# A change to a kernel

A Trainium2 kernel in raw Bass for eight cores. Each change is traced through the code before it is run; then its result is given, and at the end why.

## The inputs

From the reference program:

~~~python
D_MODEL = 2048
BATCH = 1
SEQ = 8192
DEPTH = 2
MEM_LEN = 256
HEAD_DIM = 128
N_MIX_HEADS = D_MODEL // HEAD_DIM
MEM_HEADS = 4
MEM_W = MEM_HEADS * HEAD_DIM
ATTN_GROUPS = ((128, 1), (512, 4), (2048, 16))
ATTN_HEADS = N_MIX_HEADS - MEM_HEADS
HEADS_PER_GROUP = ATTN_HEADS // len(ATTN_GROUPS)
ATTN_W = ATTN_HEADS * HEAD_DIM
ATTN_OUT_W = HEADS_PER_GROUP * HEAD_DIM
BLK = 128
SGU_GROUPS = ATTN_HEADS
SGU_GROUP_DIM = HEAD_DIM
SGU_W = SGU_GROUPS * SGU_GROUP_DIM
SGU_CHUNK = 128
ROT_DIM = HEAD_DIM // 4
ROPE_THETA = 500000.0
FFN_HIDDEN = ((8 * D_MODEL // 3 + 255) // 256) * 256
NORM_EPS = 1e-6
LN_EPS = 1e-5
NEG_INF = -1e30
kernel_name = 'hybrid_dilated_attn_gmlp_memory_trunk'
def setup_inputs(seed: int = 0) -> dict:
    key = jax.random.key(seed)
    ks = jax.random.split(key, 24)
    n_a = (DEPTH + 1) // 2
    n_b = DEPTH // 2
    def dense(k, shape, fan_in):
        return jax.random.normal(k, shape, jnp.float32) * (fan_in ** -0.5)
    def gain(k, shape):
        return 1.0 + 0.02 * jax.random.normal(k, shape, jnp.float32)
    def small(k, shape):
        return 0.02 * jax.random.normal(k, shape, jnp.float32)
    x = jax.random.normal(ks[0], (BATCH, SEQ, D_MODEL), jnp.float32)
    mem = jax.random.normal(ks[1], (BATCH, MEM_LEN, D_MODEL), jnp.float32)
    offset = jax.random.randint(ks[2], (BATCH, 1), 0, 4096, dtype=jnp.int32)
    positions = offset + jnp.arange(SEQ, dtype=jnp.int32)[None, :]
    return {
        'x': x,
        'mem': mem,
        'positions': positions,
        'mix_norm': gain(ks[3], (DEPTH, D_MODEL)),
        'mem_norm': gain(ks[4], (DEPTH, D_MODEL)),
        'w_mem_kv': dense(ks[5], (DEPTH, D_MODEL, 2 * MEM_W), D_MODEL),
        'ffn_norm': gain(ks[6], (DEPTH, D_MODEL)),
        'w_gate': dense(ks[7], (DEPTH, D_MODEL, FFN_HIDDEN), D_MODEL),
        'w_up': dense(ks[8], (DEPTH, D_MODEL, FFN_HIDDEN), D_MODEL),
        'w_down': dense(ks[9], (DEPTH, FFN_HIDDEN, D_MODEL), FFN_HIDDEN),
        'attn_w_in': dense(ks[10], (n_a, D_MODEL, 3 * ATTN_W + MEM_W), D_MODEL),
        'attn_w_out': dense(ks[11], (n_a, ATTN_OUT_W + MEM_W, D_MODEL), ATTN_OUT_W + MEM_W),
        'sgu_w_in': dense(ks[12], (n_b, D_MODEL, 2 * SGU_W + MEM_W), D_MODEL),
        'sgu_ln_g': gain(ks[13], (n_b, SGU_W)),
        'sgu_ln_b': small(ks[14], (n_b, SGU_W)),
        'sgu_w_spatial': dense(ks[15], (n_b, SGU_GROUPS, SGU_CHUNK, SGU_CHUNK), SGU_CHUNK),
        'sgu_b_spatial': gain(ks[16], (n_b, SGU_GROUPS, SGU_CHUNK)),
        'sgu_w_out': dense(ks[17], (n_b, SGU_W + MEM_W, D_MODEL), SGU_W + MEM_W),
        'final_norm': gain(ks[18], (D_MODEL,)),
    }
~~~

## The kernel

This version passes the check below. Parts that the changes do not touch are left out, as marked.

~~~python
import heapq
import numpy as np
import concourse.bass as bass
import concourse.mybir as mybir
from contextlib import ExitStack
from concourse.bass_utils import run_bass_kernel_spmd
F32 = mybir.dt.float32
BF16 = mybir.dt.bfloat16
F16 = mybir.dt.float16
I32 = mybir.dt.int32
AF = mybir.ActivationFunctionType
ALU = mybir.AluOpType
NCORES = 8
TOK = 1024
DM = 2048
FF = 5632
HALO = 2688
EPS = 1e-6
LN_EPS = 1e-5
KB = 1024
# ... lines 21 to 23 left out
class Op:
    __slots__ = ("eng", "ins", "wr", "dur", "deps", "raw", "prio", "slot", "cnt", "pos", "start",
                 "end", "cons", "after", "follow", "nd", "lat", "tbl", "waits", "sig", "clk", "ready")
class Prog:
# ... lines 28 to 45 left out
        o.eng, o.dur, o.slot, o.lat, o.tbl = eng, dur, slot, lat, tbl
# ... lines 47 to 80 left out
        o.after = list(after)
# ... lines 82 to 87 left out
    def schedule(self):
# ... lines 89 to 94 left out
                d.cons.append(o)
        free = {e: 0.0 for e in ENGS}
        fut = {e: [] for e in ENGS}
        rdy = {e: [] for e in ENGS}
# ... lines 99 to 105 stand in the diff
                seq += 1
        glob = []
        while True:
            best = None
            for e in ENGS:
                if rdy[e]:
                    t = free[e]
                elif fut[e]:
# ... lines 114 to 116 left out
                if best is None or t < best[0]:
                    best = (t, e)
            if best is None:
                break
            t, e = best
            while fut[e] and fut[e][0][0] <= t:
                _, p, s, o = heapq.heappop(fut[e])
                heapq.heappush(rdy[e], (p, s, o))
            _, _, o = heapq.heappop(rdy[e])
            o.start = t
            dur = o.dur
            if o.tbl is not None and o.tbl != curtbl:
# ... lines 129 to 139 stand in the diff
            o.pos = len(order[e])
            order[e].append(o)
            glob.append(o)
            for c in o.follow:
# ... lines 144 to 147 left out
            for c in o.cons:
                c.nd -= 1
                c.ready = max(c.ready, o.end + (0.02 if c.eng == e and o.slot is None else o.lat))
# ... lines 151 to 200 left out
    def build(self):
# ... lines 202 to 211 left out
        with ExitStack() as es:
# ... lines 213 to 216 left out
            def replay(e):
                def body(eng):
                    for o in self.order[e]:
                        for key, d in o.waits:
                            eng.wait_ge(sems[key], 16 * d.cnt if d.slot is not None else cnt[d])
# ... lines 222 to 228 left out
            for name, meth in (("sp", block.sync), ("pe", block.tensor), ("act", block.scalar),
                               ("dve", block.vector), ("pool", block.gpsimd)):
# ... lines 231 to 238 left out
class Buf:
# ... lines 240 to 252 left out
    def r(self, lo=0, hi=None):
        hi = self.n if hi is None else hi
        return ("S", self.off + lo * self.es, self.off + hi * self.es)
    def r3(self, nb, stride, lo, hi):
        return [("S", self.off + (b * stride + lo) * self.es, self.off + (b * stride + hi) * self.es) for b in range(nb)]
XB = [("g3", 0, 512), ("g3", 1, 512), ("g3", 2, 512), ("g3", 3, 512), ("g2", 0, 512), ("g1", 0, 128),
# ... lines 259 to 262 left out
W0_QM = (12, 13)
W0_S = 14
NFF = FF // 128
DGROUPS = [(0, 14), (14, 16), (30, 14)]
# ... lines 267 to 276 left out
def build():
    nc = bass.Bass("TRN2", target_bir_lowering=False)
    P = Prog(nc)
    def din(name, shape, dt=F32):
        return nc.dram_tensor(name, list(shape), dt, kind="ExternalInput").ap()
    xo = din("xo", [TOK, DM])
    xT = din("xT", [128, XOFF[-1]])
    memT_d = din("memT", [128, 4096])
# ... lines 285 to 290 left out
    w0 = din("w0", [26, 128, 4096])
    wo0 = din("wo0", [4, 128, 4096])
    wkv = din("wkv", [8, 128, 4096])
# ... lines 294 to 304 left out
    park = nc.dram_tensor("park", [128, 4 * HALO + 6144], BF16).ap()
    def sb(name, off, nbytes, dt=BF16, arena=None):
        return Buf(nc, name, off, nbytes, dt, arena=arena)
    arenas = [(nc.alloc_sbuf_tensor_at(f"units{i}", [128, n], F16, offset=BASE + lo), lo)
              for i, (lo, n) in enumerate(((0, 24 * KB), (112 * KB, 46 * KB + 384)))]
# ... lines 310 to 313 left out
    hT16 = sb("hT16", 56 * KB, 32 * KB, F16)
    Vh = sb("Vh", 0, 4 * HALO * 2)
    KTh = sb("KTh", 21 * KB, 4 * HALO * 2)
    Vo = sb("Vo", 88 * KB, 24 * KB)
    QK = [sb("QK0", 44 * KB, 12 * KB), sb("QK1", 144 * KB, 12 * KB)]
    tabC = sb("tabC", 198144, 4 * KB, F32)
    tabS = sb("tabS", 198144 + 4 * KB, 4 * KB, F32)
    repC = sb("repC", 182 * KB, 2 * KB, F32)
# ... lines 322 to 335 stand in the diff
    cjunk = sb("cjunk", 203 * KB + 512, 512, F32)
    hTq = sb("hTq", 0, 32 * KB, F16)
    Sq = [sb(f"Sq{i}", (128 + 8 * i) * KB, 8 * KB, F16) for i in range(3)]
    fring = [sb(f"fr{i}", o_ * KB, 8 * KB, F16) for i, o_ in enumerate((112, 184, 120, 192))]
    fT = [sb(f"ft{i}", o_ * KB, 8 * KB, F16) for i, o_ in enumerate((152, 160))]
    fst = [sb(f"fs{i}", 40 * KB + 2048 * i, 2048, F16) for i in range(4)]
    snap = [sb(f"snap{i}", 168 * KB + 2048 * i, 2048, F32) for i in range(6)]
    upb = [sb(f"upb{i}", 180 * KB + 1024 * i, 1024, F16) for i in range(4)]
# ... lines 344 to 350 stand in the diff
    tV = [sb(f"tV{i}", o_ * KB, 4 * KB, F16) for i, o_ in enumerate((200, 184, 188))]
    tU = sb("tU", 40 * KB, 8 * KB, F16)
# ... lines 353 to 360 stand in the diff
    rdm = sb("rdm", 190 * KB, 2048, F32)
    pm = [sb(f"pm{i}", 185 * KB + 1024 * i, 1024) for i in range(2)]
    xnA = [sb(f"xnA{i}", 192 * KB + 4096 * i, 4096, F16) for i in range(2)]
    xnB = [sb("xnB0", 44 * KB, 4096, F16), sb("xnB1", 40 * KB, 4096, F16)]
    rden0 = sb("rden0", 187 * KB, 4096, F32)
    rsb = [sb(f"rsb{i}", int(o_ * KB), 2048, F32) for i, o_ in enumerate((187, 189, 201.5, 106))]
    junkA = sb("junkA", 200 * KB, 3072)
    junkB = [sb("junkB0", 143 * KB, 2048), sb("junkB1", 190 * KB, 2048)]
    masks = sb("masks", 191 * KB, 2432)
# ... lines 370 to 374 left out
    rsm = sb("rsm", o, 1024, F32)
# ... lines 376 to 381 left out
    psall = nc.alloc_psum_tensor("psall", [128, 8, 512], F32)
    def bank(b):
        return psall[:, b, :]
    def bankb(b):
        return psall[:, b, :].bitcast(F16)
    def PB(b):
        return ("P", b)
# ... lines 389 to 398 left out
    def kreg(k):
        return ("K", k)
# ... lines 401 to 405 left out
    def pe(ins, rd, wr, n, cnt=None, **kw):
        c = len(ins) if cnt is None else cnt
        return P.op("pe", ins, rd, wr, c * mmt(n), **kw)
    def act(f, rd, wr, n, tbl=None, **kw):
        return P.op("act", f, rd, wr, actt(n), tbl=tbl, **kw)
    def dve(f, rd, wr, n, acc=1, **kw):
        return P.op("dve", f, rd, wr, dvet(n, acc), **kw)
    def spdma(f, rd, wr, slot, mb, **kw):
        return P.op("sp", f, rd, wr, mb / 0.33, slot=slot, **kw)
    def pooldma(f, rd, wr, slot, mb, **kw):
        return P.op("pool", f, rd, wr, mb / 0.33, slot=slot, **kw)
    class Ring:
# ... lines 418 to 421 left out
        def load(self, src, half=False, at=None):
            if at is None:
                at = self.order[self.n % 4]
                self.n += 1
            key = (at, half)
            if key not in self.bufs:
                self.bufs[key] = sb(f"ring{at}_{int(half)}", at * KB, 8 * KB, F16 if half else BF16)
            self.gen[at] = self.gen.get(at, 0) + 1
            rb = self.bufs[key]
            pooldma(lambda g: g.dma_start(out=rb.ap, in_=src), [], [rb.r()], f"w{at}", 2.1)
            return rb
    R = Ring()
# ... lines 434 to 442 left out
    def interleave(a, b):
        na, nb = len(a), len(b)
        j = 0
        for i, f in enumerate(a):
            f()
            while j < nb and (j + 1) * na <= (i + 1) * nb:
                b[j]()
                j += 1
        while j < nb:
            b[j]()
            j += 1
# ... lines 454 to 462 left out
    def rot_tables():
# ... lines 464 to 466 left out
        for which, dst in ((0, tabS), (1, tabC)):
            src = tang
            if which == 1:
                dve(lambda v: v.tensor_scalar(out=tcm.ap, in0=tang.ap, scalar1=float(np.pi / 2), scalar2=None, op0=ALU.add),
                    [tang.r()], [tcm.r()], 1024)
                src = tcm
# ... lines 473 to 490 left out
    def rot_group(rt, rb_, n, ca, sa, treg, outs, on_act):
        ta, ro = rta.ap[:, 0:n], rt.ap[:, 0:n]
        dve(lambda v: v.stream_shuffle(out=ta, in_=ro, mask=SHUF), [rt.r(0, n)], [rta.r(0, n)], n)
        dve(lambda v: v.tensor_tensor(out=ro, in0=ro, in1=ca, op=ALU.mult), [rt.r(0, n)] + treg, [rt.r(0, n)], n)
        dve(lambda v: v.tensor_tensor(out=ta, in0=ta, in1=sa, op=ALU.mult), [rta.r(0, n)] + treg, [rta.r(0, n)], n)
        dve(lambda v: v.tensor_tensor(out=rb_.ap[:, 0:n], in0=ro, in1=ta, op=ALU.add), [rt.r(0, n), rta.r(0, n)], [rb_.r(0, n)], n)
        for q, (dst, dreg, view) in enumerate(outs):
            src = view(rb_.ap[32 * q:32 * q + 32, 0:n])
            if on_act:
                act(lambda a, dst=dst, src=src: a.copy(out=dst, in_=src), [rb_.r(0, n)], dreg, n)
            else:
                dve(lambda v, dst=dst, src=src: v.tensor_copy(out=dst, in_=src), [rb_.r(0, n)], dreg, n, 4)
    sq_i = [0]
# ... lines 504 to 511 stand in the diff
        else:
            sid, sg, step, base = 2 + own, hT, TOK, own * n
        ri = 3
        if own is None:
            ri = rs_i[0] % 3
            rs_i[0] += 1
        rb = rsb[ri]
        b = nextbank((6, 7))
        def quarter(qd):
            return sg.ap.rearrange("p (k t) -> p k t", t=step)[:, qd * 4:qd * 4 + 4, base:base + n] if own is not None else sg[qd * 4 * n:(qd + 1) * 4 * n]
        def qreg(qd):
            return [sg.r(k * step + base, k * step + base + n) for k in range(qd * 4, qd * 4 + 4)]
        def front(after=(), pre=True):
# ... lines 525 to 533 left out
            for hf in range(2):
                bufs = []
                for qq in range(2):
                    qd = hf * 2 + qq
# ... lines 538 to 573 left out
        def scale(k):
            def f():
                lo = k * step + base
                dst = sg[lo:lo + n]
                do = dst if own is None else hT16[lo:lo + n]
                f_ = lambda v: v.scalar_tensor_tensor(out=do, in0=dst, scalar=gT[g0 + k:g0 + k + 1], in1=rb[0:n], op0=ALU.mult, op1=ALU.mult)
                if own is None:
                    dve(f_, [sg.r(lo, lo + n), rb.r(0, n), gT.r()], [sg.r(lo, lo + n)], n)
                else:
                    dve(f_, [sg.r(lo, lo + n), rb.r(0, n), gT.r()], [sg.r(lo, lo + n)], n)
            return f
        return front, [scale(k) for k in range(16)], sg, rb
    def x_src(bi):
        n = XB[bi][2]
        return lambda qd: xT[:, XOFF[bi] + qd * 4 * n: XOFF[bi] + (qd + 1) * 4 * n]
    TILE0 = {0: 0, 1: 4, 2: 8, 3: 12, 4: 16, 5: 20}
# ... lines 590 to 598 stand in the diff
        return rb
    VPOS = {2: 0, 3: 1, 0: 2, 1: 3}
    def halo_units(bi, hb, rb):
        kind, _, n = XB[bi]
        gi = {"g3": 2, "g2": 1, "g1": 0}[kind]
        units = []
        def vunit(tt):
            def f():
                ws = [weights(("v", gi, h), w0[W0_V[gi][h]]) for h in range(2)]
                b = nextbank(P0B)
                for k0 in range(0, 16, 2):
                    w = ws[k0 // 8]
# ... lines 611 to 646 left out
        for nm, tab, rep in (("C", tabC, repC), ("S", tabS, repS)):
# ... lines 648 to 650 left out
            rr = [kreg("rep%s%d" % (nm, h)) for h in range(4)]
# ... lines 652 to 655 left out
    def own_tile(row, gi, j):
        if gi == 2:
            return strided(row, 8, j, 0, 128)
        if gi == 1:
            r4, bb = j // 2, j % 2
            return strided(row, 4, r4, 128 * bb, 128)
        return row[:, j * 128:(j + 1) * 128]
    def own_v(gi):
        units = []
        def unit(j):
            def f():
                ws = [weights(("v", gi, h), w0[W0_V[gi][h]]) for h in range(2)]
                b = nextbank(P0B)
                for hf in range(2):
                    pe([(lambda t, k=k, hf=hf: t.matmul(
# ... lines 671 to 679 stand in the diff
        units = []
        def kunit(m):
            def f():
                w = weights(("mk", layer, m // 2), wkv[layer * 4 + m // 2])
                b = nextbank(pool)
                c0 = (m % 2) * 128
                pe([(lambda t, k=k: t.matmul(bank(b)[:, 0:256], w[k * 256 + c0:k * 256 + c0 + 128], mT[k * 256:(k + 1) * 256],
                                             start=(k == 0), stop=(k == 15))) for k in range(16)],
                   [w.r(), mT.r(0, 4096)], [PB(b)], 256)
                act(lambda a: a.copy(out=KT[m * 256:(m + 1) * 256], in_=bank(b)[:, 0:256]), [PB(b)],
                    [KT.r(m * 256, (m + 1) * 256)], 256)
            return f
        def vunit(mt):
            def f():
                ws = [weights(("mv", layer, h), wkv[layer * 4 + 2 + h]) for h in range(2)]
                b = nextbank(pool)
                for hf in range(2):
                    pe([(lambda t, k=k, hf=hf: t.matmul(bank(b), mT[(hf * 8 + k) * 256 + mt * 128:(hf * 8 + k) * 256 + mt * 128 + 128],
                                                 ws[hf][k * 512:(k + 1) * 512], start=(hf == 0 and k == 0), stop=(hf == 1 and k == 7)))
                        for k in range(8)], [ws[hf].r(), mT.r(0, 4096)], [PB(b)], 512)
                act(lambda a: a.copy(out=VT[mt * 512:(mt + 1) * 512], in_=bank(b)), [PB(b)],
                    [VT.r(mt * 512, (mt + 1) * 512)], 512)
            return f
        return [kunit(m) for m in range(4)] + [vunit(mt) for mt in range(2)]
    def hA(hf, th):
# ... lines 705 to 719 stand in the diff
            3: (hq3(1, 0), hq3(0, 0), hq3(1, 0), ALU.subtract, hreg(0, 0) + hreg(1, 0), hreg(1, 0)),
            4: (s3[2], hq3(0, 1), s3[1], ALU.subtract, hreg(0, 1) + [sr[1]], [sr[2]])}[which]
        dve(lambda v: v.tensor_tensor(out=out, in0=x, in1=y_, op=op), rd, wr, 2048, 2)
    pc_i = [0]
    sa_i = [0]
# ... lines 725 to 732 stand in the diff
            st["rt"] = rot_take()
        def sums():
            dve(lambda v: v.tensor_tensor(out=T[0:2048], in0=w[1024:3072], in1=w[0:2048], op=ALU.subtract), [w.r(0, 3072)], [T.r(0, 2048)], 2048, 2)
            dve(lambda v: v.tensor_tensor(out=T[2048:3072], in0=w[2048:3072], in1=T[0:1024], op=ALU.subtract),
                [w.r(2048, 3072), T.r(0, 1024)], [T.r(2048, 3072)], 1024, 2)
            dve(lambda v: v.tensor_tensor(out=T[3072:4096], in0=w[3072:4096], in1=T[2048:3072], op=ALU.subtract),
                [w.r(3072, 4096), T.r(2048, 3072)], [T.r(3072, 4096)], 1024, 2)
# ... lines 740 to 757 left out
        def qdst(gi, th, rows):
            row = QK[arg[0] % 2].ap[0:rows, gi * 2 * TOK:gi * 2 * TOK + TOK]
# ... lines 760 to 764 left out
        def target(c, th, rows):
            s, gi = arg
            qk = QK[s % 2]
# ... lines 768 to 774 left out
        def out(c, th, src, sreg, s_):
            if kind == "qm":
                la = (4 + 2 * arg + c) * TOK + th * 512
# ... lines 778 to 783 left out
            if s_ is not None:
                dve(lambda v, src=src: v.tensor_tensor(out=s_.ap, in0=src, in1=s_.ap, op=ALU.add), [sreg, s_.r()], [s_.r()], 512)
                src, sreg = s_.ap, s_.r()
# ... lines 787 to 819 left out
        for gi in range(3):
# ... lines 821 to 823 left out
    def xnorm(bi):
        kind, th, n = XB[bi]
        return norm_T(x_src(bi), n, 0, own=th if kind == "own" else None, halo=None if kind == "own" else bi)
# ... lines 827 to 839 left out
    def run(fs):
        for f in fs:
            f()
    v_, k_ = halo_units(0, n0[2], n0[3])
    run(v_ + k_)
    n2, no0 = xnorm(2), xnorm(6)
    d2 = n2[0]()
    no0[0](after=d2[3:])
    v_, k_ = halo_units(1, n1[2], n1[3])
    interleave(v_ + k_, no0[1])
    n3, no1 = xnorm(3), xnorm(7)
    d3 = n3[0]()
    no1[0](after=d3[3:])
    v_, k_ = halo_units(2, n2[2], n2[3])
# ... lines 854 to 874 stand in the diff
        sl = slice(k * 256, (k + 1) * 256)
# ... lines 876 to 952 stand in the diff
        for mt in range(2):
            sb_ = nextbank(scb)
            p = pt[pt_i[0] % len(pt)]
            pt_i[0] += 1
            pp.append(p)
            pe([lambda t, sb_=sb_, mt=mt: t.matmul(bank(sb_), memKT[m * 256 + mt * 128:m * 256 + mt * 128 + 128], q_ap, start=True, stop=True)],
               [memKT.r(m * 256, m * 256 + 256)] + q_reg, [PB(sb_)], 512)
            act(lambda a, sb_=sb_, p=p: a.activation(out=p.ap, in_=bank(sb_), func=AF.Exp, scale=128 ** -0.5), [PB(sb_)], [p.r()], 512, tbl="exp")
        for mt in range(2):
            pe([lambda t, mt=mt: t.matmul(bank(accb), memV[mt * 512 + m * 128:mt * 512 + m * 128 + 128], pp[mt].ap, start=(mt == 0), stop=(mt == 1)),
                lambda t, mt=mt: t.matmul(bank(denb), ones, pp[mt].ap, start=(mt == 0), stop=(mt == 1))],
               [memV.r(), pp[mt].r(), ON_R], [PB(accb), PB(denb)], 512)
        act(lambda a: a.activation(out=rv, in_=bank(denb), func=AF.Ln), [PB(denb)], [rr], 512, tbl="exp")
        mem_last[0] = act(lambda a: a.activation(out=rv, in_=rv, func=AF.Exp, scale=-1.0), [rr], [rr], 512, tbl="exp")
# ... lines 967 to 979 stand in the diff
        touched = set()
        state = {"prev": None}
        sv, sk = VPOS[s % 2], s % 2
        def kv_h(tile):
            lo, lv = sk * HALO + tile * 128, sv * HALO + tile * 128
# ... lines 985 to 991 stand in the diff
            p = pt[pt_i[0] % 3]
            pt_i[0] += 1
            q = pm[pm_i[0] % 2]
            pm_i[0] += 1
            mm = []
            c = 0
            rdk, rdv = [qk.r(gi * 2 * TOK, (gi * 2 + 2) * TOK)], []
            offs = []
            for (kv, q_ap, nq, pvs) in items:
                so = bank(sb_)[:, c:c + nq]
                if len(q_ap.shape) == 3:
                    so = so.rearrange("p (a b) -> p a b", a=q_ap.shape[1])
                mm.append(lambda t, so=so, kv=kv, q_ap=q_ap: t.matmul(so, kv[0], q_ap, start=True, stop=True))
# ... lines 1005 to 1016 left out
            def pv():
                mm2 = []
                for (kv, q_ap, nq, pvs), off in zip(items, offs):
                    for (h, rhs_of, out_of) in pvs:
# ... lines 1021 to 1023 left out
                        a_, d_ = out_of(half_of(4, h)), out_of(half_of(6, h))
# ... lines 1025 to 1032 left out
        def g1_item(kt):
            kv = kv_h(20) if kt < 0 else kv_o(0, kt)
            qlo, qhi = max(kt, 0), min(kt + 1, 7)
            q_ap = Q[0][:, qlo * 128:(qhi + 1) * 128]
            cuts = [qlo, 4, qhi + 1] if qlo == 3 else [qlo, qhi + 1]
            pvs = []
            for a_, b_ in zip(cuts, cuts[1:]):
                pvs.append((a_ // 4,
                            lambda q, off, a_=a_, b_=b_: q[off + (a_ - qlo) * 128:off + (b_ - qlo) * 128].rearrange("p (j r i) -> p j r i", r=16, i=8),
                            lambda hb, a_=a_, b_=b_: hb.rearrange("p (r j i) -> p j r i", j=4, i=8)[:, a_ % 4:a_ % 4 + b_ - a_]))
            return (kv, q_ap, (qhi - qlo + 1) * 128, pvs)
        def g2_item(r4, kb):
            kv = kv_h(16 + r4) if kb < 0 else kv_o(1, r4 * 2 + kb)
            qlo, qhi = max(kb, 0), min(kb + 1, 1)
            nq = (qhi - qlo + 1) * 128
            pvs = [(q_, lambda q, off, q_=q_: q[off + (q_ - qlo) * 128:off + (q_ - qlo) * 128 + 128].rearrange("p (a i) -> p a i", i=32),
                    lambda hb: hb.rearrange("p (a r i) -> p r a i", a=4, r=4)[:, r4])
                   for q_ in range(qlo, qhi + 1)]
            return (kv, Q[1][:, r4 * 256 + qlo * 128:r4 * 256 + qlo * 128 + nq], nq, pvs)
        def g3_halo(r):
            return (kv_h(r), Q[2][:, r * 64:r * 64 + 64], 64,
                    [(h, lambda q, off, h=h: q[off + h * 32:off + h * 32 + 32], lambda hb: hb[:, r * 32:r * 32 + 32]) for h in range(2)])
        def g3_own(j):
# ... lines 1056 to 1078 stand in the diff
    TORD = (0, 4, 1, 5, 2, 3, 6, 7)
    wso = {}
    for s in range(4):
        if s == 3:
            for j, at in ((0, 112), (2, 120), (1, 32), (3, 40)):
# ... lines 1084 to 1090 stand in the diff
            park_load(s + 2)
        if s < 3:
            qk_units(s + 1)
    def add_x(b, t, j):
        xa = xs[t * DM + j * 512:t * DM + j * 512 + 512]
        xr = xs.r(t * DM + j * 512, t * DM + j * 512 + 512)
        dve(lambda v: v.tensor_tensor(out=xa, in0=bank(b), in1=xa, op=ALU.add), [PB(b), xr], [xr], 512)
    xn_i = [0]
    def sq_part(t, out, lo, hi):
        ms, ms_r = stat()
        act(lambda a: a.activation(out=out[0:hi - lo], in_=xs[t * DM + lo:t * DM + hi], func=AF.Square, scale=ACC, accum_out=ms),
            [xs.r(t * DM + lo, t * DM + hi)], [out.r(0, hi - lo), ms_r], hi - lo)
# ... lines 1103 to 1128 left out
        for _ in range(3):
# ... lines 1130 to 1132 left out
        lo = ((tok // 512 * 2 + k // 8) * 8 + k % 8) * 512 + tok % 512
# ... lines 1134 to 1139 left out
    def norm_tile(xn, t, g0, early, lo, hi=2048):
# ... lines 1141 to 1156 left out
    def quads(c):
# ... lines 1158 to 1162 left out
        def sr(i):
# ... lines 1164 to 1171 left out
    def oproj0(t, j):
# ... lines 1173 to 1176 left out
        for h in range(2):
            ks = ((4, 5, 6, 7, 0, 1, 2), (3,))[h]
# ... lines 1179 to 1205 left out
    def ffn(layer, tiles_done, half_done):
# ... lines 1207 to 1211 left out
        def pump():
            prog = True
            while prog:
                prog = False
                held_ = []
                for e in list(todo_):
                    key, lo, hi, req, fn = e
# ... lines 1219 to 1236 left out
        def load_upto(done):
            while nl[0] < NFF and max([q for q in range(nl[0]) if rslot(q) == rslot(nl[0])], default=-1) <= done:
                rb = bufs[nl[0]] = fring[rslot(nl[0])]
                pooldma(lambda g_, rb=rb, src=wgu[layer * NFF + nl[0]]: g_.dma_start(out=rb.ap, in_=src), [], [rb.r()], f"f{rslot(nl[0])}", 2.1)
                nl[0] += 1
        def tsum(p):
            w, T = bufs[p], fT[p % 2]
# ... lines 1244 to 1253 left out
        def steps(p):
            w, T = bufs[p], fT[p % 2]
# ... lines 1256 to 1266 left out
            def hidden(th, g_src, g_reg, u):
                sg = take(sgb, sg_i)
                act(lambda a: a.activation(out=sg.ap, in_=g_src, func=AF.Silu), [g_reg], [sg.r()], 512, tbl="silu")
                so, sr = sb_[th * 512:th * 512 + 512], sb_.r(th * 512, th * 512 + 512)
# ... lines 1271 to 1304 left out
        U = {(g, tp): (sb(f"u{layer}_{g}_{tp}", int(UPLACE[layer][g][tp][0] * KB), DGROUPS[g][1] * 512, F16, unit_arena(UPLACE[layer][g][tp][0] * KB)),
                       sb(f"v{layer}_{g}_{tp}", int(UPLACE[layer][g][tp][1] * KB), DGROUPS[g][1] * 384, F16, unit_arena(UPLACE[layer][g][tp][1] * KB))) for g in range(3) for tp in range(4)}
        steps_ = [(g, jp) for g in range(3) for jp in range(2)]
        BS = {(n, k): sb(f"b{layer}_{n}_{k}", o_ * KB, DGROUPS[steps_[n][0]][1] * 512, F16) for n in range(6) for k, o_ in zip(BKEYS, BPLACE[layer][n])}
        def uq(u, G, kh, h):
            return [u.r(k * 256 + h * 128, k * 256 + h * 128 + 128) for k in range(kh * G // 2, (kh + 1) * G // 2)]
        def unit_want(g, tp):
            f0, G = DGROUPS[g]
            u, v_ = U[g, tp]
# ... lines 1314 to 1317 left out
            sr = [v_.r(i * n, (i + 1) * n) for i in range(3)]
            r = {(kh, h): uq(u, G, kh, h) for kh in range(2) for h in range(2)}
            def load():
                spdma(lambda q: q.dma_start(out=u.ap, in_=hid[tp][:, f0 * 256:(f0 + G) * 256]),
                      [kreg(f"hid{f0 + k}") for k in range(G)], [u.r()], f"u{tp}", G * 0.066)
# ... lines 1323 to 1335 left out
        def step_want(n):
            G = DGROUPS[steps_[n][0]][1]
            w_ = G * 256
            base = DGROUPS[steps_[n][0]][0] * DM + steps_[n][1] * G * 1024
            def load(key):
                o_ = base + ("B11", "B21", "B12", "B22").index(key) * w_
                b_ = BS[n, key]
                want((n, key), b_, 0, w_, [], lambda: pooldma(lambda q: q.dma_start(out=b_.ap, in_=wd[layer][:, o_:o_ + w_]),
                                                              [U[0, 3][0].r()] if n == 1 else [], [b_.r()],
                                                              f"b{key}", G * 0.131))
            def sum_(x, y_, o_):
                x, y_, o_ = (BS[n, k] for k in (x, y_, o_))
# ... lines 1348 to 1362 left out
        def dsets(n, tps):
            g, jp = steps_[n]
            G = DGROUPS[g][1]
# ... lines 1366 to 1372 left out
            def S(i):
                o_ = i * hG * 128
                return (lambda u, k: u[1][o_ + k * 128:o_ + k * 128 + 128], lambda u: [u[1].r(o_, o_ + hG * 128)], f"U{i + 1}")
            def prod(b, a_, u, key, first, last):
                f, rg, _ = a_
# ... lines 1378 to 1404 left out
        for p in range(NFF):
            if p + 1 < NFF:
                tsum(p + 1)
            if p == 0:
                first = {q: steps(q) for q in range(3)}
                todo = [first[q][i] for q in range(3) for i in range(2)] + first[0][2:]
# ... lines 1411 to 1492 left out
        for o_, x, y_ in (("T1", "B12", "B11"), ("T2", "B22", "T1"), ("B12", "B22", "B12"), ("T4", "B21", "T2")):
# ... lines 1494 to 1569 left out
    def v_units(cb):
        B = blocks_v(cb)
# ... lines 1572 to 1608 left out
        ur, hr, rr = kreg("lnu"), kreg("lnh"), kreg("lnr")
# ... lines 1610 to 1614 left out
        for _ in range(3):
# ... lines 1616 to 1630 left out
        T = tU
# ... lines 1632 to 1637 left out
        T = tU
        o_ = pb_i[0] % 4
# ... lines 1640 to 1658 left out
        def out(c, th, src, src_r, s_=None):
# ... lines 1660 to 1690 left out
        dst, dr = g_row(g, th)
# ... lines 1692 to 1697 left out
        for th in range(2):
# ... lines 1699 to 1734 left out
        for hf in range(2):
# ... lines 1736 to 1799 left out
    own = (k <= q)
# ... lines 1801 to 1828 left out
    for gi in (2, 1, 0):
# ... lines 1830 to 1836 left out
        for gi in range(3):
# ... lines 1838 to 1851 left out
        pl = []
# ... lines 1853 to 1856 left out
        pd.append(np.concatenate(pl, axis=1))
# ... lines 1858 to 1915 left out
~~~

## The check

Each version is built for the chip and then run in the instruction-level simulator with its race detector on. The run must end, and the outputs must be finite and agree with the reference within bounds. A version can fail by a data race, a semaphore race, a deadlock, NaN or inf, wrong values, a read of memory that it has not written, or a refusal by the build. The simulator fills memory that was never written with NaN and refuses most reads of bytes that still belong to an earlier tile. The race detector takes semaphore waits and drains, with what follows from them, as order. Queue order serves between TensorE's matmuls and transposes, except in the row-tile case below; on another engine it does not order a compute instruction's write after an earlier compute instruction's read, whatever the distance. It also counts as data races, when nothing orders them, two engines on one PSUM bank and 32-partition quadrant, reads included; two matmuls from different row tiles of one tiling mode into one bank and quadrant; and two Pool instructions in which different Q7 cores both read or both write the same 16 partitions, the cores being counted from each operand's start partition. A wait on an engine's compute instruction covers its earlier compute instructions. Most reads of SBUF or PSUM bytes last written under another tensor's name are refused, padding included.

## Change 1, to the kernel above

~~~diff
--- before.py
+++ after.py
@@ -99,7 +99,7 @@
         order = {e: [] for e in ENGS}
         seq = 0
         curtbl = None
-        dma_free = 0.0
+        dma_free = {"pool": 0.0, "sp": 0.0}
         for o in self.ops:
             if o.nd == 0:
                 heapq.heappush(fut[o.eng], (0.0, o.prio, seq, o))
@@ -129,11 +129,12 @@
                 curtbl = o.tbl
                 dur += 2.6
             if o.slot is not None:
-                issue = 1.15 if e == "pool" else 0.12
+                issue = 1.15 if e == "pool" else 0.5
                 free[e] = t + issue
-                s0 = max(t + issue + 0.7, dma_free)
-                dma_free = s0 + o.dur
-                o.end = dma_free + 1.2
+                mine, other = dma_free[e], dma_free["sp" if e == "pool" else "pool"]
+                s0 = max(t + issue, mine)
+                dma_free[e] = s0 + o.dur * (0.9 if e == "pool" else 1.3) + (0.5 * min(o.dur, max(0.0, other - s0)))
+                o.end = dma_free[e] + (3.3 if e == "pool" else 2.6)
             else:
                 free[e] = t + dur
                 o.end = t + dur
@@ -322,14 +323,16 @@
     repS = sb("repS", 184 * KB, 2 * KB, F32)
     sqq = [sb(f"sq{i}", (44 + 4 * i) * KB, 4 * KB) for i in range(3)]
     stg = [sb(f"stg{i}", (144 + 16 * i) * KB, 16 * KB) for i in range(2)]
+    stgm = sb("stgm", 88 * KB, 8 * KB)
+    stg5 = sb("stg5", 160 * KB, 4 * KB)
     tang = sb("tang", 88 * KB, 4 * KB, F32)
     tki = sb("tki", 92 * KB, 4 * KB, I32)
     tkf = sb("tkf", 96 * KB, 4 * KB, F32)
     tcm = sb("tcm", 100 * KB, 4 * KB, F32)
     attnT = sb("attnT", 156 * KB, 16 * KB)
-    SA = [sb("SA0", 0, 8 * KB, F16), sb("SA1", 32 * KB, 8 * KB, F16), sb("SA2", 88 * KB, 8 * KB, F16)]
-    TA = sb("TA", 136 * KB, 8 * KB, F16)
-    snA = [sb(f"snA{i}", int(o_ * KB), 2 * KB, F32) for i, o_ in enumerate((8, 40, 96, 98, 201.5))]
+    SA = [[sb(f"SA{i}_{c}", o_ * KB, 4 * KB, F16) for c, o_ in enumerate(oo)] for i, oo in enumerate(((0, 4), (32, 36), (96, 104)))]
+    TA = {a_: sb(f"TA{a_}", a_ * KB, 8 * KB, F16) for a_ in (128, 136, 144)}
+    snA = [sb(f"snA{i}", int(o_ * KB), 2 * KB, F32) for i, o_ in enumerate((201.5, 8, 40, 88, 90))]
     rot = [sb(f"rot{i}", (176 + 2 * i) * KB, 2 * KB, F32) for i in range(2)]
     rta = sb("rta", 180 * KB, 2 * KB, F32)
     rbf = [sb(f"rbf{i}", (42 + i) * KB, KB) for i in range(2)]
@@ -344,7 +347,7 @@
     sgb = [sb(f"sgb{i}", 200 * KB + 1024 * i, 1024, F16) for i in range(3)]
     gfin = sb("gfin", 134 * KB, 8 * KB, F32)
     G1 = sb("G1", 152 * KB, 32 * KB, F16)
-    memT1p = sb("memT1p", 156 * KB, 8 * KB)
+    memT1p = sb("memT1p", 164 * KB, 8 * KB)
     Btab = sb("Btab", 32 * KB, 6 * KB, F32)
     wsT = sb("wsT", 200 * KB, 3 * KB, F16)
     onesh = sb("onesh", 188 * KB, 256, F16)
@@ -353,8 +356,8 @@
     snv = sb("snv", 152 * KB, 32 * KB, F32)
     snapU = [sb(f"snu{i}", (192 + 2 * i) * KB, 2 * KB, F32) for i in range(4)]
     ut = [sb(f"ut{i}", o_ * KB, KB, F16) for i, o_ in enumerate((203, 38, 39))]
-    mkt = sb("mkt", 152 * KB, 2 * KB, F16)
-    mvt = sb("mvt", 154 * KB, 2 * KB)
+    mkt = sb("mkt", 52 * KB, 2 * KB, F16)
+    mvt = sb("mvt", 54 * KB, 2 * KB)
     memKTs = [sb("memKT0", 172 * KB, 2048), sb("memKT1", 184 * KB, 2048, F16)]
     memVs = [sb("memV0", 174 * KB, 2048), sb("memV1", 186 * KB, 2048)]
     pts = [[sb(f"pt{l}_{i}", o_ * KB + 1024 * i, 1024) for i in range(3 - l)] for l, o_ in enumerate((182, 188))]
@@ -504,8 +507,10 @@
     rs_i = [0]
     st_i = [0]
     ACC = float(DM) ** -0.5
-    def norm_T(src_of, n, g0, keep_rs=None, own=None, halo=None):
-        if own is None:
+    def norm_T(src_of, n, g0, keep_rs=None, own=None, halo=None, stage=None):
+        if stage is not None:
+            sid, sg, step, base = stage[0], stage[1], n, 0
+        elif own is None:
             sid = st_i[0] % 2
             st_i[0] += 1
             sg, step, base = stg[sid], n, 0
@@ -590,9 +595,11 @@
     QUAD = {0: (0, 0), 1: (1, 0), 2: (2, 0), 3: (3, 0), 4: (0, 512), 5: (3, 512), 6: (1, 512), 7: (2, 512)}
     P0B = (0, 1, 2, 3, 4, 5)
     held = {}
+    WAT = {"v2": (112, 120), "k2": (128, 136), "v1": (128, 136), "k1": (112, 120), "v0": (112, 120), "k0": (128, 136),
+           "mk0": (96, 96), "mv0": (144, 152), "mk1": (144, 152), "mv1": (144, 152)}
     def weights(key, src):
         if key not in held:
-            rb = R.load(src)
+            rb = R.load(src, at=WAT["%s%d" % key[0:2]][key[2]])
             held[key] = (rb, R.gen[rb.off // KB])
         rb, g = held[key]
         assert R.gen[rb.off // KB] == g, key
@@ -671,9 +678,9 @@
                         bank(b), own_tile(hT16[k * TOK:(k + 1) * TOK], gi, j), ws[hf][(k % 8) * 512:(k % 8 + 1) * 512],
                         start=(hf == 0 and k == 0), stop=(hf == 1 and k == 15))) for k in range(hf * 8, hf * 8 + 8)],
                        [ws[hf].r(), hT.r(hf * 8 * TOK, (hf + 1) * 8 * TOK)], [PB(b)], 512)
-                lo = (gi * 8 + j) * 128
-                dst = Vo.ap.rearrange("p (s r) -> p s r", s=4)[:, :, lo:lo + 128]
-                act(lambda a: a.copy(out=dst, in_=bank(b).rearrange("p (s c) -> p s c", c=128)), [PB(b)], Vo.r3(4, 3072, lo, lo + 128), 512)
+                lo = gi * 4096 + j * 128
+                dst = Vo[gi * 4096:(gi + 1) * 4096].rearrange("p (s r) -> p s r", s=4)[:, :, j * 128:j * 128 + 128]
+                act(lambda a: a.copy(out=dst, in_=bank(b).rearrange("p (s c) -> p s c", c=128)), [PB(b)], Vo.r3(4, 1024, lo, lo + 128), 512)
             return f
         return [unit(j) for j in range(8)]
     def mem_units(layer, mT, KT, VT, pool):
@@ -705,15 +712,14 @@
         return (lambda k: hT16[(hf * 8 + k) * TOK + th * 512:(hf * 8 + k) * TOK + th * 512 + 512], hT.r3(8, TOK, hf * 8 * TOK + th * 512, hf * 8 * TOK + th * 512 + 512)
                 if hf == 0 else [hT.r(k * TOK + th * 512, k * TOK + th * 512 + 512) for k in range(8, 16)])
     def sA(i):
-        return (lambda k: SA[i][k * 512:(k + 1) * 512], [SA[i].r()])
+        return (lambda k: SA[i][k // 4][k % 4 * 512:k % 4 * 512 + 512], [q.r() for q in SA[i]])
     def forms_part(which, c):
-        ks = slice(c * 4, c * 4 + 4)
         def hq3(th, hf):
             return hT16.ap.rearrange("p (k t) -> p k t", t=TOK)[:, hf * 8 + c * 4:hf * 8 + c * 4 + 4, th * 512:th * 512 + 512]
         def hreg(th, hf):
             return [hT.r(k * TOK + th * 512, k * TOK + th * 512 + 512) for k in range(hf * 8 + c * 4, hf * 8 + c * 4 + 4)]
-        s3 = [q.ap.rearrange("p (k t) -> p k t", t=512)[:, ks, :] for q in SA]
-        sr = [q.r(c * 2048, c * 2048 + 2048) for q in SA]
+        s3 = [q[c].ap.rearrange("p (k t) -> p k t", t=512) for q in SA]
+        sr = [q[c].r() for q in SA]
         out, x, y_, op, rd, wr = {
             1: (s3[0], hq3(1, 0), hq3(1, 1), ALU.add, hreg(1, 0) + hreg(1, 1), [sr[0]]),
             2: (s3[1], s3[0], hq3(0, 0), ALU.subtract, [sr[0]] + hreg(0, 0), [sr[1]]),
@@ -725,8 +731,8 @@
     def piece0(src, kind, arg):
         p = pc_i[0]
         pc_i[0] += 1
-        w = R.load(src, True, at=(112, 120, 128)[(p + 1) % 3])
-        T = TA
+        w = R.load(src, True, at=136 if p == 0 else (120, 112)[p % 2])
+        T = TA[144 if p == 1 else (128, 136)[p % 2]]
         X, Y = (0, 1) if p % 2 == 0 else (1, 0)
         st = {}
         if kind == "qk":
@@ -854,21 +860,14 @@
     interleave(v_ + k_, no1[1])
     n4 = xnorm(4)
     n4[0]()
+    nm = norm_T(lambda qd: memT_d[:, qd * 1024:(qd + 1) * 1024], 256, 64, keep_rs=rsm, stage=(4, stgm))
+    n5 = norm_T(x_src(5), 128, 0, halo=5, stage=(5, stg5))
     v_, k_ = halo_units(3, n3[2], n3[3])
-    run(v_ + own_v(2) + k_)
+    run(v_ + k_)
     for nm_, tab in (("C", tabC), ("S", tabS)):
         for q, so in enumerate((1, 2, 1, 2)):
             spdma(lambda e, tab=tab, q=q, so=so: e.dma_start(out=tab.ap[32 * q:32 * q + 32, 0:512], in_=tab.ap[32 * so:32 * so + 32, 512:1024]),
-                  [tab.r(512, 1024)], [tab.r(0, 512)],
-                  f"rp{nm_}{q}", 0.07)
-    n5 = xnorm(5)
-    n5[0]()
-    run(own_v(1))
-    v_, k_ = halo_units(4, n4[2], n4[3])
-    run(v_ + k_)
-    nm = norm_T(lambda qd: memT_d[:, qd * 1024:(qd + 1) * 1024], 256, 64, keep_rs=rsm)
-    v_, k_ = halo_units(5, n5[2], n5[3])
-    run(v_ + k_)
+                  [tab.r(512, 1024)], [tab.r(0, 512)], f"rp{nm_}{q}", 0.07)
     nm[0]()
     mraw = nm[2]
     def mem1(k):
@@ -876,77 +875,68 @@
         dve(lambda v: v.scalar_tensor_tensor(out=memT1p[sl], in0=mraw[sl], scalar=gT[80 + k:81 + k], in1=rsm.ap, op0=ALU.mult, op1=ALU.mult),
             [mraw.r(sl.start, sl.stop), rsm.r(), gT.r()], [memT1p.r(sl.start, sl.stop)], 256)
         nm[1][k]()
-    def park_of(part, i):
-        lo, n = ((0, HALO), (2 * HALO, HALO), (4 * HALO, 3072))[part]
-        return park[:, lo + i * n:lo + (i + 1) * n]
-    def slot_of(part, s):
-        buf, n, o_ = ((Vh, HALO, VPOS[s] * HALO), (KTh, HALO, s * HALO), (Vo, 3072, VPOS[s] * 3072))[part]
-        return buf, o_, o_ + n
-    def park_store(part):
-        for i in range(2):
-            buf, lo, hi = slot_of(part, 2 + i)
-            spdma(lambda q, buf=buf, lo=lo, hi=hi, i=i: q.dma_start(out=park_of(part, i), in_=buf[lo:hi]), [buf.r(lo, hi)], [kreg(f"pk{part}{i}")], f"pk{part}{i}", 0.7)
+    PV, PK, PO = 0, 2 * HALO, 4 * HALO
+    G3, G2 = 2048, 2560
+    def park_halo(lo, hi):
+        for buf, base, o_, nm_ in ((Vh, 0, PV, "v"), (KTh, 2 * HALO, PK, "k")):
+            src = buf[base:base + 2 * HALO].rearrange("p (s r) -> p s r", s=2)[:, :, lo:hi]
+            dst = park[:, o_:o_ + 2 * HALO].rearrange("p (s r) -> p s r", s=2)[:, :, lo:hi]
+            spdma(lambda q, src=src, dst=dst: q.dma_start(out=dst, in_=src), buf.r3(2, HALO, base + lo, base + hi), [kreg("pk%s%d" % (nm_, lo))],
+                  f"pk{nm_}{lo}", (hi - lo) * 512e-6)
+    def park_own(gi):
+        spdma(lambda q: q.dma_start(out=park[:, PO + gi * 2048:PO + gi * 2048 + 2048], in_=Vo[gi * 4096:gi * 4096 + 2048]),
+              [Vo.r(gi * 4096, gi * 4096 + 2048)], [kreg("pko%d" % gi)], f"pko{gi}", 0.53)
     def park_load(s):
-        for part in range(3):
-            buf, lo, hi = slot_of(part, s - 2)
-            spdma(lambda q, buf=buf, lo=lo, hi=hi, part=part: q.dma_start(out=buf[lo:hi], in_=park_of(part, s - 2)), [kreg(f"pk{part}{s - 2}")], [buf.r(lo, hi)],
-                  f"pk{part}{s - 2}", 0.7)
-    interleave(own_v(0), [lambda k=k: mem1(k) for k in range(16)])
-    park_store(0)
-    park_store(1)
-    for c in range(2):
-        forms_part(1, c)
-        forms_part(2, c)
-    park_store(2)
-    mu = mem_units(0, nm[2], memKTs[0], memVs[0], P0B)
-    def mem1_piece(i):
-        w = R.load(wkv[4 + i], at=144)
-        if i < 2:
-            for c in range(2):
-                b, m = 2 + c, 2 * i + c
-                pe([(lambda t, k=k, b=b, c=c: t.matmul(bank(b)[:, 0:256], w[k * 256 + c * 128:k * 256 + c * 128 + 128], memT1p[k * 256:(k + 1) * 256],
-                                                       start=(k == 0), stop=(k == 15))) for k in range(16)], [w.r(), memT1p.r()], [PB(b)], 256)
-                act(lambda a, b=b, m=m: a.copy(out=mkt[m * 256:(m + 1) * 256], in_=bank(b)[:, 0:256]), [PB(b)], [mkt.r(m * 256, (m + 1) * 256)], 256)
-            return
-        hf = i - 2
-        for mt in range(2):
-            b = 4 + mt
-            pe([(lambda t, k=k, b=b, mt=mt: t.matmul(bank(b), memT1p[(hf * 8 + k) * 256 + mt * 128:(hf * 8 + k) * 256 + mt * 128 + 128],
-                                                     w[k * 512:(k + 1) * 512], start=(hf == 0 and k == 0), stop=(hf == 1 and k == 7)))
-                for k in range(8)], [w.r(), memT1p.r()], [PB(b)], 512)
-            if hf:
-                act(lambda a, b=b, mt=mt: a.copy(out=mvt[mt * 512:(mt + 1) * 512], in_=bank(b)), [PB(b)], [mvt.r(mt * 512, (mt + 1) * 512)], 512)
+        i = s - 2
+        for buf, base, o_, nm_ in ((Vh, VPOS[i] * HALO, PV, "v"), (KTh, i * HALO, PK, "k")):
+            spdma(lambda q, buf=buf, base=base, o_=o_: q.dma_start(out=buf[base:base + HALO], in_=park[:, o_ + i * HALO:o_ + (i + 1) * HALO]),
+                  [kreg("pk%s%d" % (nm_, lo)) for lo in (0, G3, G2)], [buf.r(base, base + HALO)], f"pl{nm_}{i}", 0.7)
+        dst = Vo.ap.rearrange("p (g r) -> p g r", g=3)[:, :, VPOS[i] * 1024:VPOS[i] * 1024 + 1024]
+        src = park[:, PO:PO + 6144].rearrange("p (g r) -> p g r", g=3)[:, :, i * 1024:i * 1024 + 1024]
+        spdma(lambda q: q.dma_start(out=dst, in_=src), [kreg("pko%d" % g) for g in range(3)], Vo.r3(3, 4096, VPOS[i] * 1024, VPOS[i] * 1024 + 1024),
+              f"plo{i}", 0.8)
+    n5[0]()
+    mu = mem_units(0, mraw, memKTs[0], memVs[0], P0B)
+    mu1 = mem_units(1, memT1p, mkt, mvt, P0B)
+    ov = {g: own_v(g) for g in range(3)}
+    interleave(ov[2], [lambda k=k: mem1(k) for k in range(16)])
+    park_halo(0, G3)
+    park_own(2)
     run(mu[0:2])
-    for c in range(2):
-        forms_part(3, c)
-        forms_part(4, c)
-    run(mu[2:6])
-    for gi in range(3):
-        fs = piece0(w0[W0_S + gi], "qk", (0, gi))
-        run(fs)
-        mem1_piece(gi)
-    for m2 in range(2):
-        fs = piece0(w0[W0_QM[m2]], "qm", m2)
-        run(fs)
-        if m2 == 0:
-            mem1_piece(3)
+    v_, k_ = halo_units(4, n4[2], n4[3])
+    run(v_ + mu[2:4] + k_)
+    run(ov[1][0:5] + mu[4:6] + ov[1][5:8])
+    park_halo(G3, G2)
+    park_own(1)
+    v_, k_ = halo_units(5, n5[2], n5[3])
+    run(v_ + mu1[0:2] + ov[0][0:4] + k_)
+    park_halo(G2, HALO)
+    run(mu1[2:4] + ov[0][4:7] + mu1[4:6] + ov[0][7:8])
+    park_own(0)
     spdma(lambda q: q.dma_start(out=mk1d, in_=mkt.ap), [mkt.r()], [kreg("mk1d")], "m1", 0.26)
     spdma(lambda q: q.dma_start(out=mv1d, in_=mvt.ap), [mvt.r()], [kreg("mv1d")], "m2", 0.26)
+    for which in (1, 2, 4, 3):
+        for c in range(2):
+            forms_part(which, c)
+    for gi in range(3):
+        run(piece0(w0[W0_S + gi], "qk", (0, gi)))
+    run(piece0(w0[W0_QM[0]], "qm", 0))
+    qm1 = piece0(w0[W0_QM[1]], "qm", 1)
     pt_i = [0]
     su_i = [0]
     mem_last = [None]
     pm_i = [0]
     ma_i = [0]
-    def mem_attn(layer, m, q_ap, q_reg, dst, dst_regs):
+    def mem_attn(layer, m, q_ap, q_reg, dst, dst_regs, late=False):
         memKT, memV, pt = memKTs[layer], memVs[layer], pts[layer]
         if layer:
             scb, (accb, denb) = (4, 5), (6, 7)
             rv, rr = rdm.ap, rdm.r()
             shp = lambda a: a.rearrange("p (a t) -> p a t", t=128)
         else:
-            scb, (accb, denb) = (2, 3), ((4, 5), (6, 7))[ma_i[0] % 2]
+            scb, (accb, denb) = (2, 3), (0, 1) if late else ((4, 5), (6, 7))[ma_i[0] % 2]
             ro = (ma_i[0] % 2) * 512
-            rv, rr = rden0[ro:ro + 512], rden0.r(ro, ro + 512)
+            rv, rr = (rot[0].ap, rot[0].r()) if late else (rden0[ro:ro + 512], rden0.r(ro, ro + 512))
             shp = lambda a: a
         ma_i[0] += 1
         pp = []
@@ -967,13 +957,13 @@
         i0 = shp(bank(accb))
         i1 = shp(rv)
         dve(lambda v: v.tensor_tensor(out=dst, in0=i0, in1=i1, op=ALU.mult), [PB(accb), rr], dst_regs, 512)
-    for m in range(4):
-        for th in range(2):
-            la = (4 + m) * TOK + th * 512
-            mem_attn(0, m, attnT[la:la + 512], [attnT.r(la, la + 512)], attnT[la:la + 512], [attnT.r(la, la + 512)])
+    def mem0(m, th, late=False):
+        la = (4 + m) * TOK + th * 512
+        mem_attn(0, m, attnT[la:la + 512], [attnT.r(la, la + 512)], attnT[la:la + 512], [attnT.r(la, la + 512)], late)
+    interleave(qm1, [lambda m=m, th=th: mem0(m, th) for m in range(2) for th in range(2)])
     def half_of(base, h):
         return psall[:, base + h, :]
-    def attend(s):
+    def attend(s, extra=()):
         qk, pt, rden = QK[s % 2], pts[0], rden0
         Q = [qk[gi * 2 * TOK:gi * 2 * TOK + TOK] for gi in range(3)]
         K = [qk[(gi * 2 + 1) * TOK:(gi * 2 + 2) * TOK] for gi in range(3)]
@@ -985,7 +975,7 @@
             return (KTh[lo:lo + 128], Vh[lv:lv + 128], vbf_h[:, tile:tile + 1].to_broadcast([128, 128]), [KTh.r(lo, lo + 128)],
                     [Vh.r(lv, lv + 128), kreg("vbf")])
         def kv_o(gi, j):
-            lo = sv * 3072 + (gi * 8 + j) * 128
+            lo = gi * 4096 + sv * 1024 + j * 128
             return (own_tile(K[gi], gi, j), Vo[lo:lo + 128], ones, [], [Vo.r(lo, lo + 128), ON_R])
         def batch(gi, items, masks):
             sb_ = nextbank((2, 3))
@@ -1056,23 +1046,23 @@
             return (kv_o(2, j), Q[2].rearrange("p (c r n) -> p r c n", c=2, r=8)[:, j], 128,
                     [(h, lambda q, off, h=h: q[off:off + 128].rearrange("p (c h i) -> p h c i", c=2, h=2)[:, h],
                       lambda hb: hb.rearrange("p (c r i) -> p r c i", c=2, r=8)[:, j]) for h in range(2)])
-        batch(0, [g1_item(-1), g1_item(0), g1_item(7)], (masks[0:512], 1, 512))
-        for kt in (1, 3, 5):
-            batch(0, [g1_item(kt), g1_item(kt + 1)], (masks[128:384], 2, 256))
-        for r4 in range(4):
-            batch(1, [g2_item(r4, kb) for kb in (-1, 0, 1)], (masks[512:1024], 1, 512))
-        for rb in range(2):
-            batch(2, [g3_halo(r) for r in range(rb * 8, rb * 8 + 8)], (masks[1024:1088], 8, 64))
-        for pb in range(2):
-            batch(2, [g3_own(j) for j in range(pb * 4, pb * 4 + 4)], (masks[1088:1216], 4, 128))
+        todo = [(0, [g1_item(-1), g1_item(0), g1_item(7)], (masks[0:512], 1, 512))]
+        todo += [(0, [g1_item(kt), g1_item(kt + 1)], (masks[128:384], 2, 256)) for kt in (1, 3, 5)]
+        todo += [(1, [g2_item(r4, kb) for kb in (-1, 0, 1)], (masks[512:1024], 1, 512)) for r4 in range(4)]
+        todo += [(2, [g3_halo(r) for r in range(rb * 8, rb * 8 + 8)], (masks[1024:1088], 8, 64)) for rb in range(2)]
+        todo += [(2, [g3_own(j) for j in range(pb * 4, pb * 4 + 4)], (masks[1088:1216], 4, 128)) for pb in range(2)]
+        interleave([lambda t=t: batch(*t) for t in todo], list(extra))
         state["prev"]()
-        nat = lambda x: x.rearrange("p h (r i) -> p h i r", r=16)
-        rd4 = rden.ap.rearrange("p (h i r) -> p h i r", h=2, r=16)
-        act(lambda a: a.activation(out=rd4, in_=nat(psall[:, 6:8, :]), func=AF.Ln), [PB(6), PB(7)], [rden.r()], 1024, tbl="exp")
-        act(lambda a: a.activation(out=rden.ap, in_=rden.ap, func=AF.Exp, scale=-1.0), [rden.r()], [rden.r()], 1024, tbl="exp")
-        row = attnT[s * TOK:(s + 1) * TOK].rearrange("p (h i r) -> p h i r", h=2, r=16)
-        dve(lambda v: v.tensor_tensor(out=row, in0=nat(psall[:, 4:6, :]), in1=rd4, op=ALU.mult),
-            [PB(4), PB(5), rden.r()], [attnT.r(s * TOK, (s + 1) * TOK)], 1024)
+        for h0, h1 in ((0, 1), (1, 2)) if s == 3 else ((0, 2),):
+            n = 512 * (h1 - h0)
+            nat = lambda x: x.rearrange("p h (r i) -> p h i r", r=16)
+            rd4 = rden.ap.rearrange("p (h i r) -> p h i r", h=2, r=16)[:, h0:h1]
+            rr = rden.r(h0 * 512, h1 * 512)
+            act(lambda a, rd4=rd4, h0=h0, h1=h1: a.activation(out=rd4, in_=nat(psall[:, 6 + h0:6 + h1, :]), func=AF.Ln), [PB(b) for b in range(6 + h0, 6 + h1)], [rr], n, tbl="exp")
+            act(lambda a, h0=h0, h1=h1: a.activation(out=rden[h0 * 512:h1 * 512], in_=rden[h0 * 512:h1 * 512], func=AF.Exp, scale=-1.0), [rr], [rr], n, tbl="exp")
+            row = attnT[s * TOK:(s + 1) * TOK].rearrange("p (h i r) -> p h i r", h=2, r=16)[:, h0:h1]
+            dve(lambda v, row=row, rd4=rd4, h0=h0, h1=h1: v.tensor_tensor(out=row, in0=nat(psall[:, 4 + h0:4 + h1, :]), in1=rd4, op=ALU.mult),
+                [PB(b) for b in range(4 + h0, 4 + h1)] + [rr], [attnT.r(s * TOK + h0 * 512, s * TOK + h1 * 512)], n)
     def x_load(t, after=()):
         spdma(lambda q: q.dma_start(out=xs[t * DM:(t + 1) * DM], in_=xo[t * 128:(t + 1) * 128, :]), list(after),
               [xs.r(t * DM, (t + 1) * DM)], f"xs{t}", 1.05)
@@ -1084,7 +1074,7 @@
                 wso[j] = R.load(wo0[j], at=at)
             for i, t in enumerate(TORD[0:7]):
                 x_load(t, [wso[2].r()] if i > 1 else [])
-        attend(s)
+        attend(s, [lambda m=m, th=th: mem0(m, th, True) for th in range(2) for m in (2, 3)] if s == 3 else ())
         if s == 3:
             x_load(7, [wso[2].r()])
         if s < 2:
~~~

### Trace

1. The diff, hunk by hunk.
- `dma_free` and the DMA timing: model times only.
- `stgm` 88-96 KB, `stg5` 160-164 KB; `SA` halves at 0/4, 32/36, 96/104 KB; `TA` at 128/136/144 KB; `snA` reordered, now with 88 and 90 KB.
- `memT1p` to 164 KB; `mkt`/`mvt` to 52/54 KB.
- `norm_T` gains `stage`; `WAT` fixes the ring address for each weight.
- `own_v` lays `Vo` out by group first: `lo = gi * 4096 + j * 128`.
- `sA`, `forms_part`, `piece0`: new buffers and addresses.
- Phase order, `park_halo`, `park_own`, `park_load` and memory units rewritten.
- `mem_attn` gains `late` (banks 0, 1 and `rot[0]`); `kv_o` follows the `Vo` layout; `attend` gains `extra`, with its tail split for s=3.

2. Do the timing numbers alter an order that correctness needs? `free[e]` and `o.end`, with the priorities, choose an order among operations, while `nd` counts dependencies. Both dictionary keys, "pool" and "sp", exist. Only the choice of schedule moves, and waits still come from the dependencies.

3. Can `nm` and `n5`, constructed before `halo_units(3, ...)`, clobber n3's data? The `rsb` indices run n0..n4 = 0,1,2,0,1, then nm = 2 and n5 = 0. Index 0 is n3's too, but `n5[0]()` follows `run(v_ + k_)` for block 3. n4 stages at 144-160 KB and n3 at 160-176 KB, so `stg5` and `memT1p` reuse only n3's bytes, later in program order. `stgm` holds 16*256 two-byte elements, 8192 bytes; `stg5` holds 16*128, 4096 bytes. Both fit. The body of `front` is left out; its slot names for sids 4 and 5 cannot be checked.

4. Do the fixed ring addresses survive the generation assert? v2 sits at 112/120 and k2 at 128/136; `ov[2]` uses v2 before k1 reloads 112. v1 loads at 128/136 for block 4 and `ov[1]` uses it before k0. v0 at 112/120 lasts through `ov[0]`, while k0 takes 128/136. mk0 at 96-104 KB is read by `mu[0:4]`, before `ov[1]` writes those bytes. mv0 at 144/152 comes after block 4 has read n4's stage. mk1 and mv1 reuse 144/152 in sequence. The printed keys all resolve; the halo k key is left out.

5. Is `mraw` whole when `mu[4:6]` reads it? It occupies 88-96 KB. `ov[2]` writes 104-112 KB and `ov[1]` 96-104 KB; `ov[0]`, which writes 88-96 KB, starts only after `mu[4:6]`. `memT1p` (164-172 KB) is read by mu1 before the qm pieces write `attnT` rows 4 to 7 in the same bytes. `mkt` and `mvt` are stored before QK0 is written in program order. No loss here.

6. Does the park format match on both sides? Halo columns are stored as 0:2048, 2048:2560 and 2560:2688 for both heads, together 2688. `park_own(gi)` stores elements gi*4096 to +2048, positions 0 and 1, which are heads 2 and 3. `park_load(s)` takes i*1024 from each 2048 block into `VPOS[i] * 1024`; for s=3, i=1, the position is 3. `kv_o` reads `gi * 4096 + 3 * 1024 + j * 128`. The indices agree.

7. Do the forms and pieces fit in the freed bytes? Parked parts of `Vo` are now 88-92, 96-100 and 104-108 KB. `snA` takes 88-92 and `SA[2]` takes 96-100 and 104-108. Form order 1, 2, 4, 3 still reads the second token half before form 3 rewrites it. For p=0 the weight is at 136 and T at 128; p=1: 112 and 144; p=2: 120 and 128; p=3: 112 and 136. No piece overlaps its own T.

8. Does late memory attention collide with attend(3)? It uses score banks 2, 3 and accumulators 0, 1; attend accumulates in 4 to 7, and no `qk_units` follows s=3. Each shared score tile is complete in its own operations. For the interleaved `qm1`, the piece takes banks 0 and 1, apart from memory attention's 2 to 7, but its products are left out; no fault is asserted.

9. Which bytes does attend(3) read from `Vo`, under the new layout? With `Vo` at 88 KB and two-byte elements, position 3 lies at:
- gi=0: elements 3072-4096, bytes +6144 to +8192, that is 94-96 KB.
- gi=1: elements 7168-8192, 102-104 KB.
- gi=2: elements 11264-12288, 110-112 KB.
The old layout put it at 3*3072 elements, +18432 bytes, in 106-112 KB only.

10. Does something else write 94-96 or 102-104 KB first? At s=3, before `attend(s, ...)`, the loop `for i, t in enumerate(TORD[0:7]): x_load(t, ...)` runs. `TORD[0:7]` is 0, 4, 1, 5, 2, 3, 6, so tiles 5 and 6 are loaded ahead and only 7 after attend. Each tile is DM fp32 elements, 8 KB, and `xs` is 64 KB. Its declaration is left out, so the printed neighbours must place it. It stays live through the FFN beside `hTq` 0-32, `fst` 40-48, `fring` from 112, `Sq` 128-152, `fT` 152-168, `snap`, `upb` and `fring` up to 200 KB. The only 64 KB gap is 48-112 KB. The split at tile 7 agrees: tile 7 at 104-112 KB was the only one over the old head-3 bytes at 106-112.

11. Following the bytes: tile 5 is 48+40 = 88 to 96 KB, and tile 6 is 96 to 104 KB. `park_load(3)`, issued after attend(1), writes V for head 3 at 94-96 and 102-104 KB. `x_load(5)` and `x_load(6)` then write x over them. The extra read, `[wso[2].r()]`, orders them behind a weight load and protects nothing in `Vo`. attend(3) afterwards issues `batch(0, ...)`, whose PV matmuls read `Vo[lo:lo + 128]` with lo from 3072. Could the tracker put attend first? The write precedes the read in program order, so the overlapping regions make the read wait on the x load. The access is thus ordered, which argues against a race, but the bytes belong to `xs` while the read is named `Vo`.

12. Weighing: the printed parts of staging, ring addresses, park format and banks close. The overwritten V of head 3 happens on every schedule. The simulator refuses most reads of bytes last written under another tensor's name, so this likely comes before any wrong output is compared. The forecast is a refused read in attend(3); the remaining doubt is the unprinted placement of `xs`.

Verdict before the run: it reads memory that it has not written, or goes out of bounds (chance of passing: 6 in 100).

### Result

The version read memory that it had not written, or went out of bounds.

~~~text
RuntimeError: Attempt to read data for sbuf tensor Vo_50 (id: 13) accessed memory that's potentially conflicting with
  - xs_45 (line 246, 
~~~

## Trying a fix

Steps 9 to 11 found this fault: the refused Vo_50 read is head 3's V, and xs_45 is the tensor that tiles 5 and 6 wrote over it. The message is cut after line 246. Both loads must follow attend(3); moving them keeps the new layout.

~~~diff
--- before.py
+++ after.py
@@ -1073,9 +1073,10 @@
             for j, at in ((0, 112), (2, 120), (1, 32), (3, 40)):
                 wso[j] = R.load(wo0[j], at=at)
-            for i, t in enumerate(TORD[0:7]):
+            for i, t in enumerate((0, 4, 1, 2, 3)):
                 x_load(t, [wso[2].r()] if i > 1 else [])
         attend(s, [lambda m=m, th=th: mem0(m, th, True) for th in range(2) for m in (2, 3)] if s == 3 else ())
         if s == 3:
-            x_load(7, [wso[2].r()])
+            for t in (5, 6, 7):
+                x_load(t, [wso[2].r()])
         if s < 2:
             park_load(s + 2)
~~~

Tiles 0 to 4 end at 88 KB, below Vo. Tiles 5, 6 and 7 now follow every head-3 read in program order, so the overlapping byte ranges make each load wait. Slots and transfer counts stay the same, and the output projection still comes later. The remaining risk is a fault that the refusal hid, in the unprinted products of qm1 interleaved with memory attention, or in buffers reused after attention. Chance of passing: 73 in 100.

The patched version passed the check.

The pass confirms that holding `x_load(5)` and `x_load(6)` back until after attend(3) cures the refused read; the patched version was not run on a chip. The new layout stays, and what is given up is the preload of tiles 5 and 6 during attend(3). "Both loads must follow" is too strong: moving head 3's V would also serve. "Tiles 0 to 4 end at 88 KB" and "the output projection still comes later" rest on left-out lines.

## Why change 1 failed

The deciding rule is the check's refusal of bytes last written under another tensor's name. The region tracker keeps program order, park load, then x loads, then attention reads, so the overwrite is ordered and still destroys V. The old layout kept head 3 in the bytes of tile 7 alone, which was already loaded after attend(3). By the code, a chip would multiply by x bytes in place of V and give wrong values; not run.

The trace in hindsight. Steps 9 to 11 decided it, and their numbers hold on recounting. Step 10 inferred the base of `xs` from its neighbours because the declaration is left out; the message confirms an overlap of `xs` with `Vo`, not the exact base. Steps 3, 4 and 8 left the slot names, the halo k key and the piece's products open. The patched version passes with those lines unchanged, which settles these doubts for the check only. The trace named no second fault, and the run showed none.

To carry over. When a buffer's inner layout is reordered, recompute in bytes where its last-used part now lies, and compare that with every later tenant of the same bytes that is loaded before the last read.
